# A change to a kernel

A Trainium2 kernel in Tile. Each change is traced through the code before it is run; then its result is given, and at the end why.

## The inputs

From the reference program:

~~~python
D_MODEL = 1024
BATCH = 1
SEQ = 256
DEPTH = 2
CTX_LEN = 256
GRID_W = 64
N_EVEN = (DEPTH + 1) // 2
N_ODD = DEPTH // 2
ALPHA = (2.0 * DEPTH) ** 0.25
BETA = (8.0 * DEPTH) ** -0.25
N_MOD = 9
D_FF = 2816
LN_EPS = 1e-6
D_FOURIER = D_MODEL // 2
FOURIER_GROUPS = 8
D_HYENA = D_MODEL // 2
HY_ORDER = 2
HY_SHORT = 3
HY_EMB = 33
HY_HID = 64
HY_FAST_DECAY = 0.3
HY_SLOW_DECAY = 1.5
HY_TARGET = 1e-2
EV_IN = D_FOURIER + (HY_ORDER + 1) * D_HYENA
CHUNK = 64
GLA_HEADS = 4
GLA_DK = D_MODEL // 16
GLA_DV = D_MODEL // 8
GLA_RANK = 16
GLA_TAU = 16.0
D_GLA = GLA_HEADS * GLA_DV
HG_HEADS = 4
HG_D = 128
D_HG = HG_HEADS * HG_D
OD_SIZES = (GLA_HEADS * GLA_DK, GLA_HEADS * GLA_DK, D_GLA, D_GLA, GLA_RANK, GLA_RANK,
            D_HG, D_HG, D_HG, D_HG, D_HG)
OD_IN = sum(OD_SIZES)
kernel_name = 'hybrid_fourier_hyena_gla_hgrn2_prefix_dit'
_drawn_inputs = setup_inputs
def setup_inputs(seed: int = 0) -> dict:
    key = jax.random.key(seed)
    ks = iter(jax.random.split(key, 28))
    D = D_MODEL
    def nrm(shape, scale):
        return jax.random.normal(next(ks), shape, jnp.float32) * scale
    return {
        'x': nrm((BATCH, SEQ, D), 1.0),
        'c': nrm((BATCH, D), 1.0),
        'ctx': nrm((BATCH, CTX_LEN, D), 1.0),
        'c_ctx': nrm((D,), 1.0),
        'mod_w': nrm((DEPTH, D, N_MOD * D), D ** -0.5),
        'mod_b': nrm((DEPTH, N_MOD * D), 0.02),
        'ffn_w_in': nrm((DEPTH, 2, D, 2 * D_FF), D ** -0.5),
        'ffn_w_out': nrm((DEPTH, 2, D_FF, D), D_FF ** -0.5 * BETA),
        'ln_g': 1.0 + nrm((DEPTH, 3, D), 0.02),
        'ln_b': nrm((DEPTH, 3, D), 0.02),
        'ev_w_in': nrm((N_EVEN, D, EV_IN), D ** -0.5),
        'ev_w_out': nrm((N_EVEN, D_FOURIER + D_HYENA, D), (D_FOURIER + D_HYENA) ** -0.5 * BETA),
        'hy_conv_w': nrm((N_EVEN, HY_SHORT, 3 * D_HYENA), HY_SHORT ** -0.5),
        'hy_conv_b': nrm((N_EVEN, 3 * D_HYENA), 0.02),
        'hy_w1': nrm((N_EVEN, HY_EMB, HY_HID), HY_EMB ** -0.5),
        'hy_b1': nrm((N_EVEN, HY_HID), 0.02),
        'hy_w2': nrm((N_EVEN, HY_HID, HY_HID), HY_HID ** -0.5),
        'hy_b2': nrm((N_EVEN, HY_HID), 0.02),
        'hy_w3': nrm((N_EVEN, HY_HID, 2 * HY_ORDER * D_HYENA), HY_HID ** -0.5),
        'hy_freq': 1.0 + nrm((N_EVEN, HY_HID), 0.02),
        'hy_skip': nrm((N_EVEN, HY_ORDER, D_HYENA), 1.0),
        'od_w_in': nrm((N_ODD, D, OD_IN), D ** -0.5),
        'od_w_out': nrm((N_ODD, D_GLA + D_HG, D), (D_GLA + D_HG) ** -0.5 * BETA),
        'gla_a_up': nrm((N_ODD, 2, GLA_RANK, GLA_HEADS * GLA_DK), GLA_RANK ** -0.5),
        'gla_a_b': nrm((N_ODD, 2, GLA_HEADS * GLA_DK), 0.02),
        'gla_norm_g': 1.0 + nrm((N_ODD, GLA_DV), 0.02),
        'hg_lb': nrm((DEPTH, D_HG), 0.1),
        'hg_norm_g': 1.0 + nrm((N_ODD, HG_D), 0.02),
    }
def setup_inputs(seed=0):
    import zlib
    import numpy as np
    out = dict(_drawn_inputs(seed))
    spreads = {}
    factors = {'ctx': 2.955,
     'hy_conv_b': 6.292,
     'hy_b1': 8.0,
     'hy_b2': 8.0,
     'hy_freq': 8.0,
     'gla_a_b': 8.0,
     'gla_norm_g': 8.0,
     'hg_lb': 5.137,
     'hg_norm_g': 8.0}
    for name, (base, spread) in spreads.items():
        noise = np.random.default_rng([zlib.crc32(name.encode()), seed]).standard_normal(out[name].shape)
        drawn = base * np.exp(spread * noise) if base else spread * noise
        out[name] = jnp.asarray(drawn.astype(out[name].dtype))
    for name, factor in factors.items():
        out[name] = (out[name] * factor).astype(out[name].dtype)
    return out
~~~

## The kernel

This version passes the check below. Parts that the changes do not touch are left out, as marked.

~~~python
from contextlib import ExitStack
import numpy as np
import concourse.bass as bass
import concourse.tile as tile
from concourse import mybir
from concourse._compat import with_exitstack
F32 = mybir.dt.float32
F32R = mybir.dt.float32r
BF16 = mybir.dt.bfloat16
I32 = mybir.dt.int32
AF = mybir.ActivationFunctionType
ALU = mybir.AluOpType
PSUM = bass.MemoryType.PSUM
DRAM = bass.MemoryType.DRAM
P = 128
D = 1024
KD = D // P
L = 256
# ... lines 19 to 22 left out
ALPHA = 4.0 ** 0.25
EPS = 1e-6
# ... lines 25 to 30 left out
GATE_ROW = {(0, 2): 0, (0, 5): 1, (0, 8): 2, (1, 2): 3, (1, 5): 4, (1, 8): 5}
COL_OF = {0: 0, 1: 1, 3: 2, 4: 3, 6: 4, 7: 5}
class Stream:
    def __init__(self, nc, pool, tag, bufs, spare, ahead_load, ahead_split):
        self.nc, self.pool, self.tag, self.bufs, self.spare = nc, pool, tag, bufs, spare
        self.units = []
        self.raw, self.split = {}, {}
        self.n_load = self.n_split = self.pos = 0
        self.ahead_load, self.ahead_split = ahead_load, ahead_split
    def add(self, src, split=True, spare=False, pool=False):
# ... lines 41 to 52 left out
    def split_to(self, i):
        while self.n_split <= min(i, len(self.units) - 1):
            j = self.n_split
            self.load_to(j + self.ahead_load)
            src, split, spare, pool = self.units[j]
            if split:
                w = self.raw.pop(j)
                if spare:
                    hi, lo = self.spare([P, 1024], F32R, "hi"), self.spare([P, 1024], F32R, "lo")
                else:
                    hi = self.pool.tile([P, 1024], F32R, tag="whi", name=f"whi{j}")
                    lo = self.pool.tile([P, 1024], F32R, tag="wlo", name=f"wlo{j}")
                self.nc.scalar.copy(hi, w)
                self.nc.vector.tensor_tensor(lo, w, hi.bitcast(F32), op=ALU.subtract)
                self.split[j] = (hi, lo)
            self.n_split += 1
    def split_spare(self, i):
        while self.n_split <= i and self.n_split < len(self.units) and self.units[self.n_split][2]:
            self.split_to(self.n_split)
    def get(self, limit=1 << 30):
        i = self.pos
        self.split_to(max(i, min(i + self.ahead_split, limit - 1)))
        self.load_to(self.n_split - 1 + self.ahead_load)
        self.pos += 1
        return self.split.pop(i) if self.units[i][1] else self.raw.pop(i)
# ... lines 78 to 80 left out
def g_(n, d):
    SEEN[n] = G0.get(n, d)
    return G.get(n, G0.get(n, d))
FL0 = {'tl00': 0, 'tl30': 1, 'tl10': 1, 'c0': 1, 'xT31': 0, 'tl21': 0, 'xT01': 0, 'tl20': 0, 'w3': 1, 'te11': 0, 'fl10': 1, 'w0': 1, 'xT20': 0, 'te01': 1, 'te10': 0, 'xT21': 0, 'te21': 1, 'fl00': 0, 'xT11': 0, 'te20': 1, 'te31': 1, 'w1': 1, 'tl01': 0, 'xT10': 0, 'c1': 0, 's20': 1, 'tl11': 1, 's21': 0, 'te30': 0, 'xT00': 0, 'fl01': 1, 'tl31': 1, 'fl11': 1, 'xT30': 0, 'ab1': 0, 'w2': 1, 'ab0': 1}
class Flags:
    def get(self, n, d):
        return g_("F" + n, int(FL0.get(n, d)))
# ... lines 88 to 96 left out
def kernel_body(ctx: ExitStack, tc: tile.TileContext, a, out, stop=None):
# ... lines 98 to 100 left out
    wp = ctx.enter_context(tc.tile_pool(name="wp", bufs=3))
    sp = ctx.enter_context(tc.tile_pool(name="sp", bufs=31))
    hp = ctx.enter_context(tc.tile_pool(name="hp", bufs=1))
    tp = ctx.enter_context(tc.tile_pool(name="tp", bufs=4))
    ps = ctx.enter_context(tc.tile_pool(name="ps", bufs=8, space=PSUM))
# ... lines 106 to 108 left out
    def S(shape, dt=F32, name="s"):
        count[0] += 1
        return sp.tile(shape, dt, tag="s", name=f"{name}{count[0]}")
    def H(shape, dt=F32, name="h"):
        count[0] += 1
        return tp.tile(shape, dt, tag="h", name=f"{name}{count[0]}", bufs=5)
# ... lines 115 to 117 left out
    def PS(name="ps"):
        count[0] += 1
        return ps.tile([P, 512], F32, tag="ps", name=f"{name}{count[0]}")
    ws = Stream(nc, wp, "raw", 3, S, 2, 2)
    ms = Stream(nc, wp, "mraw", None, S, 2, 0)
    bg = []
    def step(n=1):
        for _ in range(n):
            while bg:
                try:
                    next(bg[0])
                    break
                except StopIteration:
                    bg.pop(0)
    def flush():
        while bg:
            step()
    def run(*gens):
        for g in gens:
            for _ in g:
                pass
    def run_some(g, n):
        for _ in range(n):
            next(g, None)
    def chain(*gens):
        for g in gens:
            yield from g
    def zipped(*gens):
        gens = list(gens)
        while gens:
            for g in list(gens):
                try:
                    next(g)
                except StopIteration:
                    gens.remove(g)
            yield
# ... lines 154 to 173 left out
    def split(dst_hi, dst_lo, src, lo_eng=None):
        act.copy(dst_hi, src)
        (lo_eng or dve).tensor_tensor(dst_lo, src, dst_hi.bitcast(F32), op=ALU.subtract)
# ... lines 177 to 197 left out
    gates = []
# ... lines 199 to 220 left out
    hT = {}
# ... lines 222 to 225 left out
    def load_ln(ln, l, n, gate, streams=2):
        ln.append(bcast(a["ln_g"][l, n:n + 1, :], "lng"))
        yield
        ln.append(bcast(a["ln_b"][l, n:n + 1, :], "lnb"))
        ln.append([])
        for s in range(streams):
            yield
            ln[2].append(bcast(gate_d[gate, s:s + 1, :], "gate"))
        yield
# ... lines 235 to 304 left out
    key = ["s"]
# ... lines 306 to 327 left out
    def new_hT():
        t = hp.tile([P, KD, 2, T], F32R, tag="hT", name=f"hT{count[0]}")
        for k in range(KD):
            hT[k] = t[:, k]
        hT["all"] = t
    def transposed(g, xn):
        pt = PS("ptr")
# ... lines 335 to 337 left out
    def to_hT(t, g, xn, l, m, pt=None, eng=None):
        s = t // 2
        if pt is None:
            pt = transposed(g, xn)
# ... lines 342 to 358 left out
    def close(t, y, gate, g, b, ax, eps, nxt, late=False, fine=False):
        yield from post_ln(t, y, gate, g, b, ax, eps, fine)
        if nxt is None:
            return
        xn = {}
        yield from norm(t, xn)
        if "all" not in hT:
            new_hT()
        tr = zipped(to_hT(t, 0, xn[t], *nxt), to_hT(t, 1, xn[t], *nxt))
        if late:
            pend[t] = tr
        else:
            yield from tr
# ... lines 372 to 374 left out
    def mm3(o, wh, wl, xh, xl, start, stop):
        pe.matmul(o, lhsT=wh, rhs=xh, start=start, stop=False)
        pe.matmul(o, lhsT=wh, rhs=xl, start=False, stop=False)
        pe.matmul(o, lhsT=wl, rhs=xh, start=False, stop=stop)
# ... lines 379 to 383 left out
    def tok_mm(y, w, lhs, k, t, nk):
        hh, hl = lhs(k, t)
# ... lines 386 to 388 left out
    def tok_out(lhs, nk, tiles, fill=None, tail=0, done=None, cuts=None, hmajor=False):
# ... lines 390 to 393 left out
        def mm(t, w, k, i):
            hh, hl = lhs(k, t)
            c = cols[t][i]
            mm3(y[t][i], hh, hl, w[0][:, c], w[1][:, c], k == 0, k == nk - 1)
# ... lines 398 to 406 left out
        held = {}
        last = ws.pos + tail
        limit = last
# ... lines 410 to 442 left out
    def tm_head(tiles, done, n=1):
        w = {}
        todo = None
        limit = ws.pos + 4 * n
        k0 = key[0]
# ... lines 448 to 484 left out
        for _ in range(n):
            pe.matmul(wm[:, 0:P], lhsT=ones, rhs=ones, start=True, stop=True)
    def to_features(dst, pairs, h):
        yield
        pt = PS("pt")
# ... lines 490 to 497 left out
        for kp in range(4):
# ... lines 499 to 505 left out
    def ffn(l, i, extra=(), head=None):
# ... lines 507 to 514 left out
        for f in range(2, KF):
            if f % 2 == 0:
                for s in range(2):
                    hs[s][f // 2] = S([P, 2, 2, L], F32R, name="hh")
            if f == 5 and stop == "head":
                return hs
            pa, pu = PS("pa"), PS("pu")
            fm_unit(pa)
            if todo:
                run(todo)
                todo = None
            step(1)
            fm_unit(pu)
            step(1 + f % 2)
            sa = H([P, T], name="sa")
            act.activation(sa, pa, AF.Silu)
            dve.tensor_tensor(sa, sa, pu, op=ALU.mult)
            for s in range(2):
                h = hs[s][f // 2][:, f % 2]
                split(h[:, 0], h[:, 1], sa[:, L * s:L * s + L], gp)
        return hs
    def ffn_close(l, i, hs, nxt):
        ln = []
        loads = load_ln(ln, l, 2 * i, GATE_ROW[l, 8 if i else 2])
        def lhs(k, t):
            h = hs[t // 2][k // 2][:, k % 2]
            c = slice(P * (t % 2), P * (t % 2) + P)
            return h[:, 0, c], h[:, 1, c]
        def fill(k):
            if k % 2:
                hs[0].pop(k // 2)
                step(1)
            if k in range(10, 18, 2):
                next(loads)
        def closing(t, y, late=False):
            g, b, gates = ln
            return close(t, y, gates[t // 2], g, b, 2 * ALPHA, 4 * EPS, nxt, late, not late)
        y = tok_out(lhs, KF, (0, 1), fill)
        flush()
        hT.clear()
        k0 = key[0] = f"c{l}{i}"
        bg.append(alternate(closing(0, y[0]), closing(1, y[1])))
        def done(t, y):
            if t == 3:
                hs.clear()
            ws.split_spare(ws.pos + g_(f"{k0}a{t}", 2 * t - 3))
            if t == 3:
                flush()
            bg.append(closing(t, y, True))
            now.append(t)
        def fill(k):
            if now:
                step(g_(f"{k0}s3", 1))
            elif k >= KF - TAIL:
                step(g_(f"{k0}s2", 1))
            else:
                if k % 2:
                    hs[1].pop(k // 2)
                if k >= KF - TAIL - 3:
                    ws.split_spare(ws.pos + g_(f"{k0}b{KF - TAIL - k}", 1))
                step(g_(f"{k0}s1", 2) if k > g_(f"{k0}s0", 2) else 1)
# ... lines 576 to 578 left out
    def load_consts(src, name):
        _, m, _, n = src.shape
# ... lines 581 to 587 left out
        split(t[:, :, 0], t[:, :, 1], r)
        yield t
    def sin_layer(dst, pin, bias, freq):
        v = H([dst.shape[0], L], name="sv")
        dve.tensor_scalar(v, pin, bias, freq, op0=ALU.add, op1=ALU.mult)
        n = H([dst.shape[0], L], name="sn")
# ... lines 594 to 621 left out
    def filter_hidden(zt, w1, w2, hd, hc):
        for i, w, x, n in ((0, w1, zt, 64), (1, w2, hd[0:64, 0], P)):
            p1 = PS("p1")
            pe.matmul(p1[0:n, 0:L], lhsT=w, rhs=x, start=True, stop=True)
            yield from sin_layer(hd[0:n, i], p1[0:n, 0:L], hc[0:n, i:i + 1], hc[0:n, 2:3])
    def spectrum(o, hd, w3, win, cs, skip, T=None):
        early, T = T is not None, T or S
        sd, ab, s2 = [], [], []
        def lin(tt):
            pf = [PS("pf") for _ in range(2)]
            for dr in range(2):
                r = slice(64 * dr, 64 * dr + 64)
                pe.matmul(pf[dr], lhsT=hd[r, 1, tt:L:2], rhs=w3[r, o], start=True, stop=True)
            return pf
        def norm1():
            pn = PS("pn")
# ... lines 638 to 641 left out
            ab.clear()
            return pn
        def product(c, e):
            pk = PS("pk")
            mm3(pk, cs[:, c, 0, e], cs[:, c, 1, e], sd[e][0][:, c], sd[e][1][:, c], True, True)
            return pk
        def scale():
            pr = PS("pr")
            for j in range(4):
                pe.matmul(pr[:, P * j:P * j + P], lhsT=eb[:, j], rhs=rc, start=True, stop=True)
            rs = H([P, 512], name="rs")
# ... lines 653 to 656 left out
        if early:
            lins.append(lin(1))
            yield
        for tt in range(2):
            if tt == len(lins):
                lins.append(lin(tt))
                yield
            fb = T([P, 2, 512], name="fb")
            for dr in range(2):
                dve.tensor_tensor(fb[:, dr], lins[tt][dr], win[:, tt], op=ALU.mult)
            if tt == 0:
                gp.memset(fb[0:1, 1], 0.0)
            yield
            s2.append(T([P, 2, 512], name="s2"))
            ab.append(T([P, 2, 512], name="ab"))
            (gp if not early or FL.get(f"s2{tt}", 1) else dve).tensor_tensor(s2[tt][:, 1], fb[:, 0], fb[:, 1], op=ALU.subtract)
            dve.tensor_tensor(s2[tt][:, 0], fb[:, 0], fb[:, 1], op=ALU.add)
            if early and FL.get(f"ab{tt}", 1):
                dve.scalar_tensor_tensor(ab[tt], fb, -1.0, fb, op0=ALU.mult, op1=ALU.max)
            else:
                act.activation(ab[tt], fb, AF.Abs)
            yield
            if early and tt:
                pn = norm1()
                yield
            sd.append((S([P, 2, 512], F32R, name="fhi"), S([P, 2, 512], F32R, name="flo")))
            for c in range(2):
                split(sd[tt][0][:, c], sd[tt][1][:, c], s2[tt][:, c], (gp if FL.get(f"fl{tt}{c}", c) else dve) if early else (gp if c else dve))
            yield
        if not early:
            yield
            pn = norm1()
            yield
        rc = H([P, P], name="rc")
        dve.tensor_scalar_add(rc, pn[:, 0:P], 1e-6)
        dve.reciprocal(rc, rc)
        eb = H([P, 4, P], name="eb")
# ... lines 694 to 702 left out
        else:
            for _ in range(3):
# ... lines 705 to 707 left out
        for c, e in todo:
            pk = pks.pop((c, e), None) or product(c, e)
# ... lines 710 to 714 left out
            else:
# ... lines 716 to 718 left out
                else:
                    yield from combine(o, c, kk)
            yield
    def combine(o, c, kk):
        d = H([P, 512], name="kd")
# ... lines 724 to 729 left out
    def combine_first():
        for c in range(2):
# ... lines 732 to 735 left out
            yield from combine(0, c, kk)
    def queue_even():
        for kp in range(4):
            ws.add(a["ev_tm"][kp], True, True, g_(f"qeh{kp}", kp % 2))
        for f in range(12):
            ws.add(a["ev_in"][f], True, False, g_(f"qei{f}", 0))
        for k in range(KD):
            ws.add(a["ev_out"][P * k:P * k + P, :], True, k < 5, g_(f"qeo{k}", 0))
    def even_mixer():
# ... lines 745 to 747 left out
        at = {}
        def done_a(t, y):
            at[t] = S([P, 2, 512], F32R, name="at")
            split(at[t][:, 0], at[t][:, 1], y)
        tm_head(range(NT), done_a)
        def conv(g):
            for i in range(4):
                if i % 2 == 0:
                    pair = S([P, 2, T], name="cv")
                pu = PS("pu")
# ... lines 758 to 764 left out
                cv[g].append(pair[:, i % 2])
# ... lines 766 to 769 left out
        def tok_major(g):
            for t in range(NT):
                pt = PS("pt")
                c = L * (t // 2) + t % 2
                for f in range(4):
                    pe.transpose(pt[:, P * f:P * f + P], cv[g][f][:, c:c + L - 1:2], ident)
                if g == 0:
                    if t % 2 == 0:
                        z[t // 2] = S([P, 2, 512], name="z")
                    act.copy(z[t // 2][:, t % 2], pt)
                else:
# ... lines 781 to 783 left out
                    if g_(f"ex{g}{t}", 0):
                        dve.tensor_copy(x[t // 2][:, t % 2], pt)
                    else:
                        act.copy(x[t // 2][:, t % 2], pt)
                if t == NT - 1:
                    cv[g].clear()
# ... lines 790 to 796 left out
        def forward(o, s):
            zc = []
            for c in range(2):
                pz = [PS("pz"), PS("pz")]
# ... lines 801 to 809 left out
                zc.append(t)
# ... lines 811 to 825 left out
            for n, (yy, op) in enumerate(((y0, ALU.add), (zc, ALU.subtract), (y0, ALU.subtract), (zc, ALU.add))):
                if n % 2 == 0:
                    ys[o, s].append(S([P, 2, 512], name="yf"))
                dve.tensor_tensor(ys[o, s][n // 2][:, n % 2], yy[:, 0], yy[:, 1], op=op)
                yield
        def inverse(o, s):
            for e in range(2):
                po = PS("po")
                for c in range(2):
                    pe.matmul(po, lhsT=con["idft"][:, c, e], rhs=ys[o, s][e][:, c], start=c == 0, stop=c == 1)
                yield
                x = xg[o][s][:, e]
                if o:
                    if e == 0:
                        z2[s] = S([P, 2, 512], name="z2")
                    dve.tensor_tensor(z2[s][:, e], po, x, op=ALU.mult)
                else:
                    if e == 0:
                        z[s] = S([P, 2, 512], name="z")
                    dve.tensor_tensor(z[s][:, e], po, x, op=ALU.mult)
                if e:
                    ys.pop((o, s))
                yield
        pq, yr = {}, []
        def over_tokens(s):
            for f in range(4):
                if f not in pq:
                    pq[f] = S([P, 2, 2, L], F32R, name="pq")
                pp = PS("pp")[:, 0:L]
                for tt in range(2):
                    w, m = at[2 * s + tt][:, :, P * f:P * f + P], con["four_t"]
                    mm3(pp, w[:, 0], w[:, 1], m[:, 0, 0, tt], m[:, 0, 1, tt], tt == 0, tt == 1)
                split(pq[f][:, 0, s], pq[f][:, 1, s], pp)
                if f == 3:
                    at.pop(2 * s), at.pop(2 * s + 1)
                yield
        def over_channels():
            M = 129
            for f in range(4):
                if f % 2 == 0:
                    yr.append(S([P, 2, T], name="yr"))
                pa = PS("py")[:, 0:2 * M + 2].rearrange("p (s t) -> p s t", s=2)
                pb = PS("py")[:, 0:2 * P].rearrange("p (s t) -> p s t", s=2)
                q, m = pq.pop(f), con["four_f"]
                mm3(pa, m[:, 0, 0, 0], m[:, 0, 1, 0], q[:, 0, :, 0:M + 1], q[:, 1, :, 0:M + 1], True, True)
                mm3(pb, m[:, 0, 0, 1], m[:, 0, 1, 1], q[:, 0, :, P:], q[:, 1, :, P:], True, True)
# ... lines 872 to 877 left out
        def fourier():
            for f in range(4):
                split(hT[f][:, 0], hT[f][:, 1], yr[f // 2][:, f % 2])
                yield
        def to_yt(s):
            for g in range(2):
                pt = PS("pt")
                for f in range(2):
                    for e in range(2):
                        pe.transpose(pt[:, 256 * f + P * e:256 * f + P * e + P],
                                     z2[s][:, e, P * (2 * g + f):P * (2 * g + f) + P], ident)
                yield
                y = hT["all"][:, 4 + 2 * g:6 + 2 * g, :, L * s:L * s + L]
                y = y.rearrange("p k c (i e) -> p k c e i", e=2)
                split(y[:, :, 0], y[:, :, 1], pt.rearrange("p (f e i) -> p f e i", f=2, e=2))
                yield
        def renew():
            hT.clear()
            new_hT()
# ... lines 897 to 899 left out
        for i in range(2):
            gens[f"l{i}"], gens[f"o{i}"], gens[f"t{i}"] = load_k(i), over_tokens(i), to_yt(i)
            for s in range(2):
                gens[f"f{i}{s}"], gens[f"i{i}{s}"] = forward(i, s), inverse(i, s)
        for i, (n, g) in enumerate(consts.items()):
# ... lines 905 to 913 left out
        before, after = EVEN.split("|")
        run(go(before.split()))
        return go(after.split())
# ... lines 917 to 937 left out
    def queue_odd():
        for f in range(17):
            ws.add(a["od_fm"][f], f != 6, f < g_("SPN", 4), g_(f"qoi{f}", int(f in (1, 3, 4) or f > 5 and f % 2 == 1)))
        for n in range(4):
            for kp in range(4):
                ws.add(a["od_tm"][n, kp], True, n == 3, g_(f"qot{n}{kp}", kp % 2))
        for k in range(KD):
            ws.add(a["od_out"][P * k:P * k + P, :], True, k < 5, g_(f"qoo{k}", int(k < 5)))
    def odd_mixer():
        ab_c = Q([P, 2, 2], name="abc")
        sy.dma_start(out=ab_c, in_=a["gla_a_b"])
        aup = H([P, 2, 256], name="aup")
        sy.dma_start(out=aup, in_=a["gla_up"])
        reset = []
        for d in range(2):
            t = S([P, 2 * T], name="reset")
            sy.dma_start(out=t, in_=a["scan_reset"][d:d + 1, :].to_broadcast([P, 2 * T]))
            reset.append(t)
        masks = H([P, 2, P], I32, name="masks")
# ... lines 957 to 965 left out
        V = [{}, {}]
        def fm_lat(n):
            o = PS("ql")[:, 0:L]
            w = ws.get()
            for m, (a_, b_) in enumerate(((0, 0), (1, 0), (0, 1))):
                for k in range(KD):
                    pe.matmul(o, lhsT=w[a_][:, P * k:P * k + P], rhs=hT[k][:, b_, 0:L], start=m + k == 0, stop=m == 2 and k == KD - 1)
            step(n)
            return o
        qs = S([P, 4, L], name="qh")
        for i in range(4):
            o = fm_lat(g_(f"o{i}", 2))
            act.copy(scan_view(qs[:, i]), raster(o))
            if i == g_("od2", 0):
                due(2)
            if i == g_("of", 3):
                flush()
# ... lines 983 to 989 left out
        for i in range(2):
            z = S([P, 2, 512], name="az")
            gp.memset(z, 0.0)
            az.append(z)
        pab = PS("pab")
        w = ws.get()
        for n in range(2):
            for k in range(KD):
                j = k % 4
                pe.matmul(pab[32 * j:32 * j + 32, :], lhsT=w[:, P * k:P * k + 32], rhs=hT[k][:, n, :].bitcast(F32),
                          start=n == 0 and k < 4, stop=n == 1 and k >= 4, tile_position=(0, 32 * j))
        ab = H([P, T], name="ab")
        act.copy(ab, pab)
        E, U = [], []
        def gla_exp():
            for d in range(2):
                xb = S([P, 2, T], name="xb")
                for f in range(2):
                    pg = PS("pg")
# ... lines 1009 to 1014 left out
                E.append(xb)
                yield
            for d in range(2):
# ... lines 1018 to 1022 left out
                U.append(u)
# ... lines 1024 to 1026 left out
            E.clear()
# ... lines 1028 to 1049 left out
        bg.extend([lower_bound(), gla_exp()])
        for d in range(2):
            for i in range(4):
                j = 1 + i // 2
                pf = PS("pf")
                fm_unit(pf)
                step(g_(f"of{d}{i}", 2))
# ... lines 1057 to 1064 left out
        flush()
        bg.extend([zipped(log_scan(0, j), log_scan(1, j)) for j in (1, 2)])
        bg.append(zipped(*[chain(gla_log(d), log_scan(d, 0)) for d in range(2)]))
        kg = S([P, 2, T], name="kg")
        K[0][0] = K[1][0] = kg
        for i in range(2):
            pk = PS("pk")
            fm_unit(pk)
            step(g_(f"ok{i}", 3))
# ... lines 1074 to 1121 left out
        def states(d, j):
            tb = 0 if d == 0 else 1
            kc, dt, v = KC[d, j], DT[d, j], V[min(j, 1)]
            pt, pb = PS("pt"), PS("pb")
            for f in range(2):
                for tt in range(2):
                    pe.transpose(pt[:, 256 * f + P * tt:256 * f + P * tt + P], kc[:, f, P * tt:P * tt + P], ident)
                pe.transpose(pb[:, P * f:P * f + P], kc[:, f, L:], ident)
            kT = S([P, 6, P], name="kT")
            act.copy(kT[:, 0:4], pt.rearrange("p (n c) -> p n c", n=4))
            act.copy(kT[:, 4:6], pb[:, 0:256].rearrange("p (n c) -> p n c", n=2))
            yield
            yield
            yield
            pu = PS("pu")
            for f in range(2):
                for n in range(2 if j == 0 else 1):
                    r = slice(64 * n, 64 * n + 64) if j == 0 else slice(0, P)
                    hd = 2 * f + n if j == 0 else 2 * (j - 1) + f
                    vc = slice(P * hd, P * hd + P)
                    for tt in range(2):
                        pe.matmul(pu[r, P * f:P * f + P], lhsT=kT[:, 2 * f + tt, r], rhs=v[2 + tt][:, vc], start=tt == 0, stop=tt == 1)
                    pe.matmul(pu[r, 256 + P * f:256 + P * f + P], lhsT=kT[:, 4 + f, r], rhs=v[tb][:, vc], start=True, stop=True)
            st = S([P, 2, 2, P], name="st")
            act.copy(st[:, 0].rearrange("p f v -> p (f v)"), pu[:, 0:256])
            yield
            for f in range(2):
                dve.scalar_tensor_tensor(st[:, 1, f], st[:, 0, f], dt[:, f], pu[:, 256 + P * f:256 + P * f + P], op0=ALU.mult, op1=ALU.add)
# ... lines 1150 to 1159 stand in the diff
                qk, xx = QK[d, j], XX[d, j]
                kk = (qk if c == d else xx)[r, 1, f, P * tt:P * tt + P]
                pe.matmul(pa[d][n // 2][:, P * (n % 2) + 64 * c:P * (n % 2) + 64 * c + 64], lhsT=kk,
                          rhs=qk[r, 0, f, P * tt + 64 * c:P * tt + 64 * c + 64], start=True, stop=True)
            if j:
                yield
            z = az[turn[0] % 2]
            turn[0] += 1
            for d in range(2):
                for h in range(nh // 2):
# ... lines 1170 to 1180 stand in the diff
                    pe.matmul(oc, lhsT=am[:, P * n:P * n + P], rhs=v[tt][:, P * hd:P * hd + P], start=True, stop=False)
                for d in range(2):
                    s = 0 if (d == 0) == (tt == 0) else 1
                    for oc, n, r, hd in pair:
                        pe.matmul(oc, lhsT=XX[d, j][r, 0, f, P * tt:P * tt + P], rhs=ST[d, j][r, s, f, :],
                                  start=False, stop=d == 1)
            if j == 0:
                for h in range(2):
                    act.copy(OG[:, tt].rearrange("p (f h v) -> p h f v", f=2, h=2)[:, h],
                             po[h][:, 0:256].rearrange("p (f v) -> p f v", f=2))
            else:
                act.copy(OH[:, tt, 256 * (j - 1):256 * j], po[0][:, 0:256])
            if tt:
# ... lines 1194 to 1199 stand in the diff
                w = ws.get()
                for t in tiles:
                    tm_mm(y[t], w, kp, t)
                    step(n)
            return y
        def permute(dst, src):
            for r in range(4):
                for w in range(2):
                    p0 = 64 * (r % 2) + 32 * w
                    sy.dma_start(out=dst[r:P:4, w, :], in_=src[p0:p0 + 32, r // 2, :])
        bg.extend([zipped(operands(0, j), operands(1, j)) for j in (1, 2)])
        y = tm_group(range(NT), 1)
        vl, vc, vp = (S([P, 2, 512], name="v") for _ in range(3))
# ... lines 1213 to 1215 left out
        for t in range(2):
            act.copy(vc[:, t], y[2 + t])
            V[1][t], V[1][2 + t] = vp[:, t], vc[:, t]
        OG = S([P, 2, 512], name="OG")
        OH = S([P, 2, 512], name="OH")
        bg.append(zipped(operands(0, 0), operands(1, 0)))
        for j in (1, 2):
            bg.append(zipped(states(0, j), states(1, j)))
            bg.extend([attend(j, tt) for tt in range(2)])
        y = tm_group(range(NT), 1)
        gl_, gc_ = (S([P, 2, 512], name="vg") for _ in range(2))
        for t in range(2):
            act.copy(gl_[:, t], y[t])
            act.copy(gc_[:, t], y[2 + t])
            V[0][t], V[0][2 + t] = gl_[:, t], gc_[:, t]
        gn = H([P, 2, P], name="gn")
        for n, g in enumerate(("gla_norm_g", "hg_norm_g")):
            gp.dma_start(out=gn[:, n], in_=a[g].to_broadcast([P, P]))
        def norm_heads(o, tt, gain):
            sq = H([P, 512], name="sq")
            act.activation(sq, o[:, tt], AF.Square)
            yield
            ss = Q([P, 4], name="ss")
            dve.tensor_reduce(ss, sq.rearrange("p (h v) -> p h v", h=4), axis=mybir.AxisListType.X, op=ALU.add)
            r = Q([P, 4], name="rr")
            rpow(r, ss, EPS, 1.0 / P)
            yield
            for h in range(4):
                c = slice(P * h, P * h + P)
                dve.scalar_tensor_tensor(o[:, tt, c], o[:, tt, c], r[:, h:h + 1], gain(h), op0=ALU.mult, op1=ALU.mult)
            yield
# ... lines 1247 to 1254 stand in the diff
            act.copy(gg[:, t], y[t])
        gq = S([P, 2, 512], name="gp")
        permute(gq, gg)
        def hg_gate(tt):
            act.activation(gq[:, tt], gq[:, tt], AF.Tanh, scale=0.5)
            yield
            dve.tensor_scalar(gq[:, tt], gq[:, tt], 0.5, 0.5, op0=ALU.mult, op1=ALU.add)
            dve.tensor_tensor(OH[:, tt], OH[:, tt], gq[:, tt], op=ALU.mult)
            yield
        rest = list(bg)
# ... lines 1265 to 1291 stand in the diff
        def og_yt(t):
# ... lines 1293 to 1304 stand in the diff
                ws.add(a["ffn_tm"][c, kp], True, c < 2, g_(f"qlh{c}{kp}", kp % 2 if c < 2 else 0) if c < 6 else 0)
        for k in range(KF):
            ws.add(a["ffn_out"][l, i, P * k:P * k + P, :], True, KF - TAIL <= k < KF - 1)
    def ffn_lat(l, i):
        hs = {}
        def chunk():
            y = [PS("ya"), PS("yb")]
            for kp in range(4):
                w = ws.get()
                for t in range(2):
                    tm_mm(y[t], w, kp, t)
                step(1)
            return y
        def gated(c, t, pa, pu, n):
            if t == 0:
                for f in range(0, n, 2):
                    hs[2 * c + f // 2] = S([P, 2, 2, L], F32R, name="hl")
            h = H([P, 512], name="ht")
            act.activation(h[:, 0:P * n], pa, AF.Silu)
            dve.tensor_tensor(h[:, 0:P * n], h[:, 0:P * n], pu, op=ALU.mult)
            return to_features(slice(P * t, P * t + P), [hs[2 * c + f] for f in range(n // 2)], h)
        bg.append(tm_head((0, 1), lambda t, pa, pu: gated(0, t, pa, pu, 4), 2))
        bg.append(mods([(1, 8)]))
        for c in range(1, 5):
            pa = chunk()
            pu = chunk()
            bg[0:0] = [gated(c, t, pa[t], pu[t], 4) for t in range(2)]
        p = chunk()
        bg[0:0] = [gated(5, t, p[t][:, 0:256], p[t][:, 256:512], 2) for t in range(2)]
        flush()
# ... lines 1335 to 1337 left out
        ln = []
        run(load_ln(ln, l, 2 * i, GATE_ROW[l, 8], 1))
        g, b, gates = ln
        def final(t, y):
            key[0] = "z"
            if t == 0:
                yield from post_ln(t, y, gates[0], g, b, 2 * ALPHA, 4 * EPS, True)
# ... lines 1345 to 1347 left out
            st = H([P, 4, 6], name="st")
            c0 = 0
            for p in y:
                c = slice(c0, c0 + p.shape[-1])
                dve.tensor_tensor(z[:, c], p, gates[0][:, c], op=ALU.mult)
                yield
                dve.scalar_tensor_tensor(z[:, c], X[t][:, c], 2 * ALPHA, z[:, c], op0=ALU.mult, op1=ALU.add)
# ... lines 1355 to 1362 left out
            rpow(rstd, mv[:, 1:2], 4 * EPS)
            yield
            for h in range(2):
                c = slice(512 * h, 512 * h + 512)
                dve.scalar_tensor_tensor(z[:, c], z[:, c], mv[:, 0:1], g[:, c], op0=ALU.subtract, op1=ALU.mult)
            yield
            for h in range(2):
                c = slice(512 * h, 512 * h + 512)
                dve.scalar_tensor_tensor(x1[:, c], z[:, c], rstd, b[:, c], op0=ALU.mult, op1=ALU.add)
                (act if h else sy).dma_start(out=out[0, P * t:P * t + P, c], in_=x1[:, c])
                yield
        def done(t, y):
            f = final(t, y)
            if t:
                for _ in range(3):
                    next(f)
            bg.append(f)
# ... lines 1380 to 1385 stand in the diff
        g, b, gates = ln
# ... lines 1387 to 1400 stand in the diff
            bg.append(close(t, y, gates[t // 2], g, b, ALPHA, EPS, nxt, True))
# ... lines 1402 to 1413 stand in the diff
            o = H([P, T], name="o")
            dve.tensor_tensor(o, hT[k][:, 0].bitcast(F32), hT[k][:, 1].bitcast(F32), op=ALU.add)
            sy.dma_start(out=out[k], in_=o)
    def dump_X():
        for t in range(NT):
            sy.dma_start(out=out[t], in_=X[t])
    sy.dma_start(out=cc, in_=a["c_cols"])
    gp.memset(cst, 0.0)
    dve.memset(mhalf, -0.5)
    dve.memset(ones, 1.0)
    act.activation(cst[:, :, 0:2], cc, AF.Silu)
    queue_ffn(0, 0)
# ... lines 1426 to 1437 left out
    def prepare(t):
        st = {}
        yield from norm(t, st)
        xT[t] = S([P, D], name="xT")
        for g in range(2):
            c = slice(512 * g, 512 * g + 512)
            if FL.get(f"xT{t}{g}", t < 2):
# ... lines 1445 to 1448 left out
    def first_mods():
        for h in range(2):
            for m in range(2):
                pm = PS("pm")
                for k in range(KD):
                    if k % 2 == 0:
                        w = ms.get().rearrange("p (k c) -> p k c", k=2)
                    for j in range(4):
                        pe.matmul(pm[32 * j:32 * j + 32, 0:P], lhsT=cst[:, k, :], rhs=w[:, k % 2, P * j:P * j + P],
                                  start=k == 0, stop=k == KD - 1, tile_position=(0, 32 * j))
                    if k % 2:
                        yield
                rr = H([P, P], name="modr")
                act.copy(rr, pm[:, 0:P])
                yield
                pt = PS("pt")
                pe.matmul(pt[:, 0:8], lhsT=rr, rhs=sel.rearrange("p s j -> p (s j)"), start=True, stop=True)
                dve.scalar_tensor_tensor(modc[:, 0, COL_OF[m], :, 4 * h:4 * h + 4], pt[:, 0:8].rearrange("p (s j) -> p s j", s=2),
# ... lines 1467 to 1473 left out
    first = first_mods()
# ... lines 1475 to 1477 left out
        return wp.tile(shape, F32, tag=tag, name=f"{name}{count[0]}")
# ... lines 1479 to 1482 left out
    ms.ahead_load = ws.ahead_load = 0
# ... lines 1484 to 1486 left out
    def split_cs():
        for i in range(2):
            split(cs[:, i, 0], cs[:, i, 1], con["dft"][:, i], gp if FL.get(f"c{i}", 1) else dve)
            yield
    def split_w():
        for i in range(6):
            ws.split_to(i)
            yield
    wm = PS("wm")
    def warm():
        while True:
            for _ in range(4):
# ... lines 1499 to 1512 left out
    def spec():
        yield from spectrum(0, hd, con["w3"], con["win"], cs, lambda: con["skip"], W)
    gens = {"h": filter_hidden(*hid), "f": spec(), "m": first_mods(), "c": split_cs(),
            "w": split_w(), "W": warm(), "F": loads(), "M": load_ahead(ms, 16), "R": load_ahead(ws, 6), "X": load_xs()}
    new_hT()
    def first_hT(t, g):
        yield from to_hT(t, g, None, 0, 0, xT[t][:, 512 * g:512 * g + 512], (FL.get(f"te{t}{g}", t == 0 or (t + g) % 2), FL.get(f"tl{t}{g}", t > 0 and (t + g) % 2)))
# ... lines 1520 to 1526 left out
    order = ORDER.split()
    go(order[:order.index("x")])
    def head(tiles, done):
        y = {}
        def units():
            for g in range(2):
                w = [ws.get(ws.pos + 1) for _ in range(2)]
                for t in tiles:
                    if g == 0:
                        y[t] = PS("hd")
# ... lines 1537 to 1541 left out
        gens["x"] = units()
        go(order[order.index("x"):])
        run(gens["f"], gens["x"], gens["w"])
        xT.clear()
        ms.ahead_load = ws.ahead_load = 2
        return gens["d3"]
    if stop == "hT":
        flush()
# ... lines 1550 to 1552 left out
    hs = ffn(0, 0, [zipped(chain(spectrum(1, hd, con["w3"], con["win"], cs, lambda: con["skip"]), combine_first()), mods([(0, m) for m in range(2, 8)]))], head)
# ... lines 1554 to 1556 left out
    if stop == "ffn0":
        flush()
        return dump_X()
    bg.append(even_mixer())
    if stop == "even":
        flush()
        return dump_hT()
    mixer_close(0, (0, 1, 2, 3), (0, 6))
    if stop == "evx":
        flush()
        return dump_X()
    hs = ffn(0, 1, [mods([(0, 8)] + [(1, m) for m in range(4)])])
    ffn_close(0, 1, hs, (1, 0))
    if stop == "l0":
        flush()
        return dump_X()
    hs = ffn(1, 0, [mods([(1, m) for m in range(4, 8)])])
    ffn_close(1, 0, hs, (1, 3))
# ... lines 1575 to 1582 stand in the diff
            sy.dma_start(out=out[t], in_=X[t])
        return
    ffn_lat(1, 1)
def lay_out(inputs):
    f32 = np.float32
    i = {k: np.asarray(v) for k, v in inputs.items()}
    o = {}
    o["x"] = np.concatenate([i["x"][0], i["ctx"][0]], 0)
    o["c_cols"] = np.stack([i["c"][0], i["c_ctx"]], -1).reshape(8, P, 2).transpose(1, 0, 2)
    o["mod_w0"] = i["mod_w"][0][:, 0:2 * D]
    o["mod_w"] = i["mod_w"].reshape(2, D, 9, KD, P).transpose(0, 2, 3, 4, 1)
    o["c_rows"] = np.stack([i["c"][0], i["c_ctx"]])
    o["mod_bias"] = np.broadcast_to(i["mod_b"].reshape(2, 9, 1, 8, P), (2, 9, 2, 8, P)).transpose(4, 0, 1, 2, 3)
# ... lines 1596 to 1602 left out
    o["ffn_in"] = i["ffn_w_in"].reshape(2, 2, KD, P, 2, KF, P).transpose(0, 1, 5, 4, 3, 2, 6).reshape(2, 2, KF, 2, P, 1024)
# ... lines 1604 to 1606 left out
    o["ev_in"] = i["ev_w_in"][0][:, 512:].reshape(KD, P, 12, P).transpose(2, 1, 0, 3).reshape(12, P, 1024)
# ... lines 1608 to 1617 left out
    for n, c in enumerate(("hy_b1", "hy_b2", "hy_freq")):
# ... lines 1619 to 1630 left out
    for g in range(2):
        c = slice(64 * g, 64 * g + 64)
# ... lines 1633 to 1639 left out
    o["od_fm"] = np.stack([od[:, c:c + P].reshape(KD, P, P).transpose(1, 0, 2).reshape(P, 1024) for c in cols])
# ... lines 1641 to 1648 left out
    parts.append(np.concatenate([w[:, 2560:FF], w[:, FF + 2560:]], 1))
# ... lines 1650 to 1669 left out
def kernel(**inputs):
    import concourse.bacc as _bacc
    from concourse.bass_utils import run_bass_kernel_spmd as _run
# ... lines 1673 to 1677 left out
~~~

## The check

Each version is built for the chip and then run in the instruction-level simulator with its race detector on. The run must end, and the outputs must be finite and agree with the reference within bounds. A version can fail by a data race, a semaphore race, a deadlock, NaN or inf, wrong values, a read of memory that it has not written, or a refusal by the build. The simulator fills memory that was never written with NaN and refuses most reads of bytes that still belong to an earlier tile. Tile gives a tile its slot at its first write; tiles of one tag take their slots in the order in which the code first writes them, while other ready work may be reordered; a deadlock over slots is found when the kernel is built.

## Change 1, to the kernel above

~~~diff
--- before.py
+++ after.py
@@ -1150,10 +1150,12 @@
             ST[d, j] = st
             KC[d, j] = None
             yield
-        def attend(j, tt):
-            v = V[min(j, 1)]
-            lst = [(2 * h + f, f, slice(64 * h, 64 * h + 64), 2 * f + h) for h in range(2) for f in range(2)] if j == 0 else \
+        AM = {}
+        def heads(j):
+            return [(2 * h + f, f, slice(64 * h, 64 * h + 64), 2 * f + h) for h in range(2) for f in range(2)] if j == 0 else \
                 [(f, f, slice(0, P), 2 * (j - 1) + f) for f in range(2)]
+        def scores(j, tt):
+            lst = heads(j)
             nh = len(lst)
             pa = [[PS("pF") for _ in range(nh // 2)] for _ in range(2)]
             for d, c, (n, f, r, hd) in [(d, c, p) for f in range(2) for d in range(2) for c in (d, 1 - d) for p in lst if p[1] == f]:
@@ -1170,11 +1172,12 @@
                     dve.copy_predicated(z[:, d, 256 * h:256 * h + 256].rearrange("p (n i) -> p n i", i=P),
                                         masks[:, d:d + 1, :].to_broadcast([P, 2, P]),
                                         pa[d][h][:, 0:256].rearrange("p (n i) -> p n i", i=P))
-            am = H([P, 512], name="am")
+            am = AM[j, tt] = H([P, 512], name="am")
             dve.tensor_tensor(am[:, 0:P * nh], z[:, 0, 0:P * nh], z[:, 1, 0:P * nh], op=ALU.add)
             yield
-            yield
-            po = [PS("po") for _ in range(nh // 2)]
+        def outputs(j, tt):
+            v, am, lst = V[min(j, 1)], AM.pop((j, tt)), heads(j)
+            po = [PS("po") for _ in range(len(lst) // 2)]
             for f in range(2):
                 pair = [(po[n // 2][:, P * (n % 2):P * (n % 2) + P], n, r, hd) for n, g, r, hd in lst if g == f]
                 for oc, n, r, hd in pair:
@@ -1194,6 +1197,10 @@
                 for d in range(2):
                     QK[d, j] = XX[d, j] = ST[d, j] = None
             yield
+        def attend(j, tt):
+            yield from scores(j, tt)
+            yield
+            yield from outputs(j, tt)
         def tm_group(tiles, n):
             y = {t: PS("tm") for t in tiles}
             for kp in range(4):
@@ -1247,8 +1254,7 @@
         rg = S([P, 2, 512], name="rg")
         def norm_og(t):
             return norm_heads(OG, t, lambda h: rg[:, t, P * h:P * h + P])
-        bg.append(zipped(states(0, 0), states(1, 0)))
-        bg.extend([attend(0, 0), zipped(attend(0, 1), norm_og(0))])
+        bg.extend([scores(0, 0), zipped(states(0, 0), states(1, 0)), scores(0, 1), outputs(0, 0)])
         y = tm_group(range(2), 2)
         gg = S([P, 2, 512], name="gg")
         for t in range(2):
@@ -1265,27 +1271,26 @@
         bg.clear()
         bg.append(zipped(chain(*rest), chain(zipped(*[chain(hg_gate(t), norm_heads(OH, t, lambda h: gn[:, 1])) for t in range(2)]))))
         w = {}
-        for t in range(2):
+        def readout(t, n):
             y = PS("rc")
             for kp in range(4):
                 if kp not in w:
-                    w[kp] = ws.get()
+                    w[kp] = ws.get(ws.pos + 4 - kp)
                 tm_mm(y, w[kp], kp, t)
-                step(2)
-                if t == 1 and kp == 0:
-                    ws.split_to(ws.pos + g_("AHEAD", 5))
+                step(n)
             act.activation(rg[:, t], y, AF.Silu)
             dve.tensor_tensor(rg[:, t].rearrange("p (h v) -> p h v", h=4), rg[:, t].rearrange("p (h v) -> p h v", h=4),
                               gn[:, 0:1].to_broadcast([P, 4, P]), op=ALU.mult)
-        w.clear()
-        hT.clear()
-        new_hT()
+        readout(0, 4)
+        ws.split_to(ws.pos + 2)
+        flush()
+        Y = [S([P, 2, 2, L], F32R, name="yt") for _ in range(4)]
         def to_yt(k, o):
             for f in range(2):
                 pt = PS("pt")
                 for tt in range(2):
                     pe.transpose(pt[:, P * tt:P * tt + P], o[:, tt, P * (k + f):P * (k + f) + P], ident)
-                yh, yl = hT[k + f][:, 0, 0:L], hT[k + f][:, 1, 0:L]
+                yh, yl = Y[k // 2][:, f, 0], Y[k // 2][:, f, 1]
                 act.copy(raster(yh), scan_view(pt[:, 0:L]))
                 dve.tensor_tensor(raster(yl), scan_view(pt[:, 0:L]), raster(yh).bitcast(F32), op=ALU.subtract)
                 yield
@@ -1293,12 +1298,16 @@
             pt = PS("pt")
             for f in range(4):
                 pe.transpose(pt[:, P * f:P * f + P], OG[:, t, P * f:P * f + P], ident)
-            y = hT["all"][:, 4:8, :, P * t:P * t + P]
-            split(y[:, :, 0], y[:, :, 1], pt.rearrange("p (f t) -> p f t", f=4))
-            yield
-        flush()
-        run(to_yt(0, OH), to_yt(2, OH), og_yt(0))
-        return chain(norm_og(1), iter([None] * g_("PAUSE", 9)), og_yt(1))
+            for n in range(2):
+                y = Y[2 + n][:, :, :, P * t:P * t + P]
+                split(y[:, :, 0], y[:, :, 1], pt[:, 256 * n:256 * n + 256].rearrange("p (f t) -> p f t", f=2))
+            yield
+        run(norm_og(0), to_yt(0, OH), to_yt(2, OH), og_yt(0))
+        def rest():
+            readout(1, 1)
+            w.clear()
+            hT.clear()
+        return Y, outputs(0, 1), rest, chain(norm_og(1), iter([None] * 3)), og_yt(1)
     def queue_ffn_lat(l, i):
         for c in range(11):
             for kp in range(4):
@@ -1380,6 +1389,44 @@
         tok_out(lhs, KF, (0, 1), lambda k: step(2 if k < KF - TAIL else 1), TAIL, done,
                 [slice(0, 512), slice(512, 768), slice(768, 1024)])
         flush()
+    def close_latents(Y, out1, rest, norm1, yt1, nxt):
+        ln = []
+        run(load_ln(ln, 1, 1, GATE_ROW[1, 5], 1))
+        g, b, gates = ln
+        first = ws.pos
+        limit = first + KD
+        while limit < len(ws.units) and ws.units[limit][2]:
+            limit += 1
+        w, y = {}, {t: [PS("y"), PS("y")] for t in range(2)}
+        def mm(t, k, h):
+            hh, hl = (Y[k // 2][:, k % 2, i, P * t:P * t + P] for i in range(2))
+            c = slice(512 * h, 512 * h + 512)
+            mm3(y[t][h], hh, hl, w[k][0][:, c], w[k][1][:, c], k == 0, k == KD - 1)
+        bg.append(out1)
+        for k in range(KD):
+            w[k] = ws.get(limit)
+            for h in range(2):
+                mm(0, k, h)
+            step(1)
+            ws.split_to(first + (4, 5, 6, 7, 7, 8, 9, 9)[k])
+        flush()
+        key[0] = "m1"
+        bg.append(close(0, y[0], gates[0], g, b, ALPHA, EPS, nxt, True))
+        rest()
+        run(norm1)
+        for i, (h, k) in enumerate([(h, k) for h in range(2) for k in range(4)]):
+            mm(1, k, h)
+            if i % 2:
+                step(1)
+                ws.split_to(first + 10 + i // 2)
+        run(yt1)
+        for i, (h, k) in enumerate([(h, k) for h in range(2) for k in range(4, 8)]):
+            mm(1, k, h)
+            if i % 2:
+                step(1)
+        flush()
+        bg.append(close(1, y[1], gates[0], g, b, ALPHA, EPS, nxt, True))
+        step(1)
     def mixer_close(l, tiles, nxt):
         ln = []
         run(load_ln(ln, l, 1, GATE_ROW[l, 5], tiles[-1] // 2 + 1))
@@ -1387,14 +1434,11 @@
         def lhs(k, t):
             return hT[k][:, 0, P * t:P * t + P], hT[k][:, 1, P * t:P * t + P]
         def done(t, y):
-            seen["y"] = t
             if t == tiles[-1]:
-                if not l:
-                    ws.split_spare(ws.pos + g_(f"{k0}a", 3))
+                ws.split_spare(ws.pos + g_(f"{k0}a", 3))
                 flush()
-            elif not l:
+            else:
                 ws.split_spare(ws.pos + g_(f"{k0}A{t}", 0))
-            if t != tiles[-1]:
                 older.append(t - 1)
             if t == tiles[0]:
                 key[0] = k0
@@ -1402,12 +1446,9 @@
         k0 = f"m{l}"
         def fill(k):
             step(g_(f"{k0}s", 2))
-            if l and "y" not in seen:
-                ws.split_to(first + (4, 5, 7, 8, 9, 10, 11, 11)[k])
             if k == g_(f"{k0}k", 5) and older:
                 due(older.pop())
-        older, seen = [], {}
-        first = ws.pos
+        older = []
         tok_out(lhs, KD, tiles, fill, KD, done, None, g_(f"{k0}h", 0))
     def dump_hT():
         for k in range(KD):
@@ -1575,8 +1616,7 @@
     if stop == "ffn1":
         flush()
         return dump_X()
-    bg.append(odd_mixer())
-    mixer_close(1, (0, 1), (1, 6))
+    close_latents(*odd_mixer(), (1, 6))
     if stop == "odx":
         flush()
         for t in range(2):
~~~

### Trace

1. The diff, hunk by hunk.
   - `attend` is cut into `heads`, `scores` and `outputs`, with a dict `AM` carrying the `am` tile (pool tag "h", 5 slots) between them. A new `attend` chains the two halves for j = 1, 2.
   - The j = 0 queue becomes `scores(0,0)`, the two `states`, `scores(0,1)`, `outputs(0,0)`. `outputs(0,1)` is returned.
   - The readout loop becomes `readout(t, n)`. `Y` is four tiles of tag "s" (31 slots) in place of the new hT. `to_yt` and `og_yt` write Y.
   - `odd_mixer` returns a 5-tuple, and `close_latents` consumes it with its own matmul loops (four PSUM banks) and its own weight prefetch.
   - `mixer_close` loses its l = 1 branches and `seen`. The driver calls `close_latents`.

2. Does the new `attend` keep the pace of the background list? The old one for j ≥ 1 yields after the score matmuls, after `am`, once bare, and at the end, so four times. The new one has two in `scores`, one bare and one in `outputs`, also four. All work queued before the j = 0 items advances exactly as before, so `hg_gate` meets OH in the same state at `rest = list(bg)`. Closed.

3. Names in the split functions. `scores` uses `lst`, `nh`, `turn`, `az`, and no `v`. `outputs` rebuilds `v`, `am`, `lst`; its printed body uses no `nh`. Key (0,0) is stored by `scores(0,0)` and popped by `outputs(0,0)`. Key (0,1) is stored by `scores(0,1)`, which is complete by the `flush()` after `readout(0, 4)`, and popped later in `close_latents`. For j = 0, `scores` reads QK and XX only, so running ahead of `states` is legal; ST is read first in `outputs(0,0)`, after the states. The clearing of QK, XX and ST happens under `if tt:`, in `outputs(0,1)`, the last user. The two `az` tiles alternate, and each is consumed by the `am` add in the same generator.

4. `rest` is bound twice in `odd_mixer`. `chain(*rest)` unpacks the list at once, before `def rest()` rebinds the name. `readout` closes over `w = {}` and fills four entries in t = 0; t = 1 finds them and makes no `ws.get`. After t = 0, `ws.pos` stands at the first od_out unit, which is `first` in `close_latents`. The limit `ws.pos + 4 - kp` is p+4 for each kp (pos = p+kp), so `get` stops at the last readout unit. `ws.split_to(ws.pos + 2)` then makes od_out units 0 to 2.

5. Shapes. Y tile: [P, 2, 2, 256], 4096 bytes per partition, as kT-style and hi/lo tiles of the tag already are. `Y[k // 2][:, f, 0]` is [P, 256], as `hT[k+f][:, 0, 0:L]` was. In `og_yt`, `y[:, :, 0]` is [P, 2, 128], and `pt[:, 256n:256n+256]` rearranged with f = 2 is [P, 2, 128]. n = 0 holds features 4 and 5 in Y[2], n = 1 holds 6 and 7 in Y[3]. The reader takes `Y[k // 2][:, k % 2, i, P*t:...]`: k = 4 gives Y[2] f = 0, k = 7 gives Y[3] f = 1. Agreement.

6. Are all Y bytes written before being read? `run(norm_og(0), to_yt(0, OH), to_yt(2, OH), og_yt(0))` writes Y[0] and Y[1] wholly and columns 0:128 of Y[2], Y[3]. Tile 0 reads columns 0:128 for all k. Tile 1 reads k = 0..3 first, then `run(yt1)` writes columns 128:256 of Y[2], Y[3], then k = 4..7. `norm_og(0)` reads rg[:, 0], written by `readout(0, 4)`, and OG[:, 0], written by the flushed `outputs(0,0)`. `norm1` runs after `rest()`, which writes rg[:, 1], and OG[:, 1] comes from `out1`, flushed before. No gap.

7. Accumulation of tile 1. Bank y[1][0] gets k = 0..3 then 4..7; y[1][1] likewise. `start` holds at k = 0 only, `stop` at k = 7 only. The transposes between go to another tile of one bank. The Trainium skill on PSUM says the start flag clears bits only over its own bank and quadrants, so a pause in the group is harmless. Live banks at most: two for y[0], rc, two for y[1] and pt, or y[0] plus two `po`; eight exist.

8. Weights: `limit = first + 8`, extended over spare units; the eight ffn units with c < 2 are spare, so at most first+16. Trip k = 0: get makes up to first+2, then `split_to(first+4)`. k = 3: `split_to(first+7)`. Units 5, 6, 7 are not spare unless an override says otherwise, taking exactly three `whi`/`wlo` slots. k = 5 makes first+8, k = 6 and 7 reach first+9. The tile 1 loop reaches first+10 at i = 1 and first+13 at i = 7. No fourth `whi` is asked for while 5 to 7 are held.

9. Slots of tag "s". At Y's writing, with V[0], QK, XX and ST all counted as still held: 8 readout halves, 6 od_out halves, OG, OH, rg, V[0] with 2, QK, XX and ST with 6, X[0] and X[1], Y with 4, so 31 of 31. Where `bcast` puts the three norm tiles is left out. If they are of this tag, the count asks for 34. Would that lock? Slots of V, QK, XX and ST have all returned after `outputs(0,1)`, which first-writes only PSUM and writes the existing OG; it comes behind the first matmuls on Y, but it needs no norm tile, so the norm tiles can wait for it. OH also returns after `to_yt`.

10. Later peak, with those three counted: at k = 6 there are 8 readout, 10 od_out, Y 4, OG, rg, 3, X[0] and X[1], and ffn units 0 and 1 with 4, giving 33. The split of first+9 can then wait for readout weights, freed by `rest()`. The matmuls of `readout(1, 1)` in `rest()` need only hT, w and one PSUM bank, and mm(0,7) uses unit 7, already split. In the second loop 8 readout slots and rg return and 8 are taken, and `close(0)` takes some more, so the demand may pass 31. An excess there waits for od_out units 0..3, freed by mm(1,k,1), which depend on nothing later. No cycle appears.

11. Tag "h": `am` for (0,1) is held from `scores(0,1)` to `outputs(0,1)`, beside `gn`. `masks` ends with `scores(0,1)`. That leaves three slots, while the two OH norms and `norm_og(0)` use short-lived `sq` tiles. The holder of `am` is freed by PE work that takes no "h" tile. `gn` lasts until readout(1), with at most `close(0)` partly begun; the sizes in `post_ln` are left out.

12. `readout(1, 1)` steps `close(0)` four times while the old hT is still registered. Could `close` reach `if "all" not in hT` before `hT.clear()`, leaving `to_hT` without keys? It must first pass all yields of `post_ln` and `norm`. Those lines are left out; the analogous `final` has two yields for the halves alone and further ones before its output, and `norm` adds more. Four steps do not plausibly reach it. Afterwards `new_hT` takes the one hT slot, whose old readers, readout(1), are all emitted.

13. `mixer_close` now serves l = 0 only. For l = 0 the old `not l` branches are what remains, and the `older.append` move keeps the same condition. `pend[0]` and `pend[1]` are set as before, and the last close is left in `bg` for `ffn_lat`, as the old `done` left it. `key[0] = "m1"` matches the former k0.

14. Weighing: no data-flow fault was found. The riskiest new access is the late read of `am` and ST in `outputs(0,1)`. It closes on `AM.pop((j, tt))` and on the states being flushed before. What remains is slot pressure and the hidden yields of `post_ln`. The forecast is that the version passes.

Verdict before the run: it passes the check (chance of passing: 82 in 100).

### Result

The version passed the check. It also gave the right result on a Trainium2 chip.

## Why change 1 passed

A near version deadlocked:

~~~text
DeadlockException: Deadlock detected!
Tile hT1553_12274 (needed by I-12290, InstTensorCopy from kernel.py::1296) is waiting for a slot of tag 'hT' of pool 'hp' (bufs=1); all of that tag's slots are held by hT1297_10398.
Tile raw327_12352 (needed by I-12353, InstDMACopy from kernel.py::50) is waiting for a slot of tag 'raw' of pool 'wp' (bufs=3); all of that tag's slots are held by raw324_12262, raw325_12268, raw326_12346.
If the tiles on a line above must be live at the same time, raise bufs= for their tag or give some of them another tag.
  line 1721, in kernel: build(nc, arrays, (1, L, D))
  line 1714, in build: with tile.TileContext(nc) as tc:
~~~

From that version to this one (the hunks that bear on the fault; one other is left out):

~~~diff
--- before.py
+++ after.py
@@ -1285,7 +1285,5 @@
         ws.split_to(ws.pos + 2)
         flush()
-        old = dict(hT)
-        hT.clear()
-        new_hT()
+        Y = [S([P, 2, 2, L], F32R, name="yt") for _ in range(4)]
         def to_yt(k, o):
             for f in range(2):
@@ -1293,5 +1291,5 @@
                 for tt in range(2):
                     pe.transpose(pt[:, P * tt:P * tt + P], o[:, tt, P * (k + f):P * (k + f) + P], ident)
-                yh, yl = hT[k + f][:, 0, 0:L], hT[k + f][:, 1, 0:L]
+                yh, yl = Y[k // 2][:, f, 0], Y[k // 2][:, f, 1]
                 act.copy(raster(yh), scan_view(pt[:, 0:L]))
                 dve.tensor_tensor(raster(yl), scan_view(pt[:, 0:L]), raster(yh).bitcast(F32), op=ALU.subtract)
@@ -1301,18 +1299,14 @@
             for f in range(4):
                 pe.transpose(pt[:, P * f:P * f + P], OG[:, t, P * f:P * f + P], ident)
-            y = hT["all"][:, 4:8, :, P * t:P * t + P]
-            split(y[:, :, 0], y[:, :, 1], pt.rearrange("p (f t) -> p f t", f=4))
-            yield
-        new = dict(hT)
+            for n in range(2):
+                y = Y[2 + n][:, :, :, P * t:P * t + P]
+                split(y[:, :, 0], y[:, :, 1], pt[:, 256 * n:256 * n + 256].rearrange("p (f t) -> p f t", f=2))
+            yield
         run(norm_og(0), to_yt(0, OH), to_yt(2, OH), og_yt(0))
         def rest():
-            for t in (old, new):
-                hT.clear()
-                hT.update(t)
-                if t is old:
-                    readout(1, 1)
-            old.clear()
+            readout(1, 1)
             w.clear()
-        return outputs(0, 1), rest, chain(norm_og(1), iter([None] * 3)), og_yt(1)
+            hT.clear()
+        return Y, outputs(0, 1), rest, chain(norm_og(1), iter([None] * 3)), og_yt(1)
     def queue_ffn_lat(l, i):
         for c in range(11):
@@ -1406,5 +1400,5 @@
         w, y = {}, {t: [PS("y"), PS("y")] for t in range(2)}
         def mm(t, k, h):
-            hh, hl = hT[k][:, 0, P * t:P * t + P], hT[k][:, 1, P * t:P * t + P]
+            hh, hl = (Y[k // 2][:, k % 2, i, P * t:P * t + P] for i in range(2))
             c = slice(512 * h, 512 * h + 512)
             mm3(y[t][h], hh, hl, w[k][0][:, c], w[k][1][:, c], k == 0, k == KD - 1)
~~~

The tight place is the single slot of tag "hT" (`hp`, `bufs=1`). The change defers `readout(1, 1)`, which reads the old hT through `tm_mm`, until after tile 0's output matmuls. The transposed features for those matmuls must therefore live elsewhere: `Y = [S([P, 2, 2, L], F32R, name="yt") for _ in range(4)]`, written in `to_yt` and `og_yt` and read by `mm`. The old hT stays registered until `rest()` runs `readout(1, 1)` and then `hT.clear()`.

The near version called `new_hT()` while `old = dict(hT)` still had that readout to come. Its message says hT1553_12274, needed by I-12290 (InstTensorCopy), waits for the slot held by hT1297_10398. By the hunk header `-1293,5`, line 1296 of the near version is the `act.copy(raster(yh), ...)` of `to_yt`, its first write to the new hT. The new tile needed the old one released; its release needed `readout(1, 1)`, emitted after the `mm(0, k, h)` that read the new tile. The scheduler could not bring that readout forward: its `PS("rc")` tile has tag "ps", as the `y[0]` tiles do, and tiles of one tag are first written in code order, so `mm(0, 0, 0)` had to come first. The raw327_12352 wait is likely backlog behind this.

The deciding rules are that a slot comes free only after all uses of its tile, is claimed at first write, and is claimed in code order within a tag. They come from the statement of the check and the message.

The trace in hindsight. The forecast was right. The deciding point appears only as the tail of step 12: `new_hT` takes the one slot when the old readers "are all emitted". Steps 5 and 6 show Y is complete. Step 14 ranked `am` and ST as riskiest, while the near run points to the hT slot.
Step 5 is false in "4096 bytes per partition, as kT-style": `kT = S([P, 6, P], name="kT")` is 6 × 128 × 4 = 3072 bytes; the [P, 1024] hi/lo tiles are 4096.
Step 8 is false in "unless an override says otherwise": the spare argument of the od_out units is the plain `k < 5`, and `g_(f"qoo{k}", ...)` sets only the argument after it, so units 5 to 7 are never spare.
Steps 9 and 10 guessed the tag of the norm tiles, and steps 11 and 12 rested on left-out `post_ln` lines. The pass settles that no slot deadlock occurs and that `close(0)` does no harm there; it does not settle the exact counts.

To carry over. When a reader of a tile in a one-slot tag is deferred, check that no new tile of that tag is first written before that reader while work ahead of the reader needs the new tile.
